# A change to a kernel

A Trainium2 kernel in Tile. Each change is traced through the code before it is run; then its result is given, and at the end why.

## The inputs

From the reference program:

~~~python
D_MODEL = 1024
BATCH = 1
SEQ = 512
DEPTH = 1
CHUNK = 64
D_PLE = 256
D_FF = 2816
D_CONV = 512
CONV_WIDTH = 31
N_HEADS_GLA = 4
D_GLA_K = 256
D_GLA_V = 512
HEAD_K = D_GLA_K // N_HEADS_GLA
HEAD_V = D_GLA_V // N_HEADS_GLA
GATE_RANK = 16
GATE_TAU = 16.0
D_MIX = D_CONV + D_GLA_V
D_IN = 2 * D_CONV + 2 * D_GLA_K + 2 * D_GLA_V + GATE_RANK
EPS = 1e-6
SPLIT_POINTS = (
    D_CONV,
    2 * D_CONV,
    2 * D_CONV + D_GLA_K,
    2 * D_CONV + 2 * D_GLA_K,
    2 * D_CONV + 2 * D_GLA_K + D_GLA_V,
    2 * D_CONV + 2 * D_GLA_K + 2 * D_GLA_V,
)
kernel_name = "hymba_conformer_gla_macaron_block"
_drawn_inputs = setup_inputs
def setup_inputs(seed: int = 0) -> dict:
    key = jax.random.key(seed)
    ks = jax.random.split(key, 24)
    f32 = jnp.float32
    def w(k, shape, fan_in):
        return jax.random.normal(k, shape, f32) * (fan_in ** -0.5)
    def gain(k, shape):
        return 1.0 + 0.05 * jax.random.normal(k, shape, f32)
    def bias(k, shape, scale=0.02):
        return scale * jax.random.normal(k, shape, f32)
    return {
        "x": jax.random.normal(ks[0], (BATCH, SEQ, D_MODEL), f32),
        "p": jax.random.normal(ks[1], (DEPTH, BATCH, SEQ, D_PLE), f32),
        "ffn1_norm": gain(ks[2], (DEPTH, D_MODEL)),
        "ffn1_w_in": w(ks[3], (DEPTH, D_MODEL, 2 * D_FF), D_MODEL),
        "ffn1_w_out": w(ks[4], (DEPTH, D_FF, D_MODEL), D_FF),
        "mix_norm": gain(ks[5], (DEPTH, D_MODEL)),
        "w_in": w(ks[6], (DEPTH, D_MODEL, D_IN), D_MODEL),
        "conv_w": w(ks[7], (DEPTH, CONV_WIDTH, D_CONV), CONV_WIDTH),
        "conv_b": bias(ks[8], (DEPTH, D_CONV)),
        "conv_ln_g": gain(ks[9], (DEPTH, D_CONV)),
        "conv_ln_b": bias(ks[10], (DEPTH, D_CONV)),
        "gate_w_up": w(ks[11], (DEPTH, GATE_RANK, D_GLA_K), GATE_RANK),
        "gate_b": bias(ks[12], (DEPTH, D_GLA_K), 0.1),
        "gla_norm": gain(ks[13], (DEPTH, D_GLA_V)),
        "w_out": w(ks[14], (DEPTH, D_MIX, D_MODEL), D_MIX),
        "ffn2_norm": gain(ks[15], (DEPTH, D_MODEL)),
        "ffn2_w_in": w(ks[16], (DEPTH, D_MODEL, 2 * D_FF), D_MODEL),
        "ffn2_w_out": w(ks[17], (DEPTH, D_FF, D_MODEL), D_FF),
        "ple_norm": gain(ks[18], (DEPTH, D_MODEL)),
        "ple_w_gate": w(ks[19], (DEPTH, D_MODEL, D_MODEL), D_MODEL),
        "ple_w_proj": w(ks[20], (DEPTH, D_PLE, D_MODEL), D_PLE),
        "final_norm": gain(ks[21], (D_MODEL,)),
    }
def setup_inputs(seed=0):
    import zlib
    import numpy as np
    out = dict(_drawn_inputs(seed))
    spreads = {}
    factors = {'conv_b': 4.328,
     'conv_ln_g': 2.813,
     'conv_ln_b': 7.918,
     'gate_b': 4.252,
     'gla_norm': 3.4,
     'ffn2_norm': 3.552,
     'ple_norm': 7.471}
    for name, (base, spread) in spreads.items():
        noise = np.random.default_rng([zlib.crc32(name.encode()), seed]).standard_normal(out[name].shape)
        drawn = base * np.exp(spread * noise) if base else spread * noise
        out[name] = __import__('jax').numpy.asarray(drawn.astype(out[name].dtype))
    for name, factor in factors.items():
        out[name] = (out[name] * factor).astype(out[name].dtype)
    return out
~~~

## The kernel

This version passes the check below. Parts that the changes do not touch are left out, as marked.

~~~python
from contextlib import ExitStack
import concourse.bass as bass
import concourse.tile as tile
from concourse import mybir
from concourse.masks import make_identity
from concourse._compat import with_exitstack
F32 = mybir.dt.float32
F32R = mybir.dt.float32r
I32 = mybir.dt.int32
AF = mybir.ActivationFunctionType
ALU = mybir.AluOpType
PSUM = bass.MemoryType.PSUM
P = 128
SEQ = 512
# ... lines 15 to 22 left out
CH = 64
NCH = SEQ // CH
TB = SEQ // P
# ... lines 26 to 28 left out
HALF = SEQ // 2
CUTS = ((0, 4), (4, 8), (8, 12), (12, 16), (16, 22))
class Ordered:
    def __init__(self, tc, engine):
        self.tc, self.engine, self.on, self.last, self.latest = tc, engine, False, None, None
    def __getattr__(self, name):
        call = getattr(self.engine, name)
        def run(*args, **kwargs):
            inst = call(*args, **kwargs)
            if self.on:
                if self.last is not None:
                    self.behind(inst, self.last)
                self.last = inst
# ... lines 42 to 44 left out
    def behind(self, inst, first):
        self.tc.add_manual_dep(inst.ins, first.ins.name,
# ... lines 47 to 49 left out
def block_kernel(ctx: ExitStack, tc: tile.TileContext, a: dict, out: bass.AP):
    nc = tc.nc
    pe, dve, act, pool = (Ordered(tc, e) for e in (nc.tensor, nc.vector, nc.scalar, nc.gpsimd))
    def in_order(on):
        for e in (pe, dve, act):
            e.on, e.last = on, None
    cp = ctx.enter_context(tc.tile_pool(name="const", bufs=1))
# ... lines 57 to 63 stand in the diff
        return f"{s}_{uid[0]}"
    NA = 20
    NCV = 4
    other = {}
    whole_of = {}
    def bt2(dt=F32R, s="a"):
        t = big.tile([P, 2, SEQ], dt, tag="A", bufs=NA, name=nm(s))
        hi, lo = t[:, 0], t[:, 1]
        whole_of[id(hi)] = hi, t
        return hi, lo
    def bt(dt=F32, s="a"):
        if dt not in other:
            t, other[dt] = bt2(dt, s)
            return t
        return other.pop(dt)
    def cvt(dt=F32, s="cv"):
# ... lines 80 to 104 stand in the diff
    make_identity(nc, ident)
    ones = cp.tile([P, 1], F32, name="ones")
    pool.memset(ones, 1.0)
# ... lines 108 to 111 left out
    nrow = sum(n for _, n in vecs) - 8
    vcols = {}
    def columns(names, n, tile_name, queue):
        row = cp.tile([n, P], F32, name=tile_name + "r")
        col = cp.tile([P, n], F32, name=tile_name)
        r0 = 0
        for name, m in names:
            queue.dma_start(out=row[r0:r0 + m, :], in_=a[name][0].rearrange("(r p) -> r p", p=P))
# ... lines 120 to 122 left out
        def turn():
            ps = aux()
            pe.transpose(ps[:, 0:n], row, ident[:n, :n])
# ... lines 126 to 130 left out
    act.copy(warm, ones)
# ... lines 132 to 134 left out
        for _ in range(zeroed):
            pe.matmul(idle[:, 0:P], zeros, zeros, start=True, stop=True)
        for _ in range(n):
# ... lines 138 to 141 left out
        hi, lo = bt2(s=s) if alloc is bt else (alloc(F32R, s + "H"), alloc(F32R, s + "L"))
# ... lines 143 to 149 left out
        hi, lo = bt2(s=s)
# ... lines 151 to 153 left out
        hi, lo = bt2(s=s)
        act.activation(hi, src, AF.Copy, scale=g)
# ... lines 156 to 159 left out
        return wp.tile([P, 1024], F32, tag="raw", bufs=6, name=nm("wr"))[:, :nk * ncol].rearrange(
            "p (k c) -> p k c", k=nk)
# ... lines 162 to 169 left out
        hi = wp.tile([P, 1024], F32R, tag="wh", bufs=6, name=nm("wh"))
        lo = wp.tile([P, 1024], F32R, tag="wl", bufs=6, name=nm("wl"))
# ... lines 172 to 187 left out
        pe.matmul(ps, wh, xh, start=first, stop=False)
        pe.matmul(ps, wh, xl, start=False, stop=False)
        pe.matmul(ps, wl, xh, start=False, stop=last)
# ... lines 191 to 199 left out
    def rows_of(w, k):
        part, kk = (w[k // 4], k % 4) if isinstance(w, list) else (w, k)
        return part[0][:, kk, :], part[1][:, kk, :]
    def zblock(w, x, mid={}):
        ps = bank()
        for k in range(DC):
            if k in mid:
                mid[k]()
            wh, wl = rows_of(w, k)
            mm3(ps, wh, wl, *x[k], k == 0, k == DC - 1)
        return ps
    def rsqrt_mean(ss, n, w, bufs=3, between=None):
# ... lines 212 to 224 left out
    def spread(col, copy=True):
        ps = aux()
        for j in range(TB):
            pe.transpose(ps[:, j * P:(j + 1) * P], col[:, j:j + 1].to_broadcast([P, P]), ident)
        if not copy:
            return ps
        bc = tmp("bc", bufs=1)
        act.copy(bc, ps)
        return bc
    def colsum(srcs):
        ps = aux()
# ... lines 236 to 243 left out
        t = tmp("cs", 16)[:, :TB]
# ... lines 245 to 247 left out
    class Norm:
        def __init__(self, engine=dve):
            self.engine = engine
            self.acc = bt(s="sqacc")
            self.n = 0
        def add(self, h):
# ... lines 254 to 260 stand in the diff
        def rows(self):
            return rsqrt_mean(colsum([self.acc]), D, TB)
# ... lines 263 to 269 stand in the diff
                end = last and k == ks[-1] and i == 1
                pe.matmul(o, wh[:, k - k0, cs], xh, start=(first and k == ks[0] and i == 0), stop=False, skip_group_check=True)
                pe.matmul(o, wh[:, k - k0, cs], xl, start=False, stop=False, skip_group_check=True)
                pe.matmul(o, wl[:, k - k0, cs], xh, start=False, stop=end, skip_group_check=True)
# ... lines 274 to 285 stand in the diff
    class Right:
        def __init__(self, rows, gname):
            self.rows, self.gname = rows, gname
            self.raw, self.op = {}, {}
# ... lines 290 to 296 stand in the diff
                for jj in range(2):
                    c = 4 * k + 2 * jp + jj
                    act.activation(t[:, jj], hT[c][:, half * HALF:(half + 1) * HALF], AF.Copy, scale=vec(self.gname, c))
        def sums1(self, jp):
            b11, b12 = self.raw[0, 0, jp], self.raw[0, 1, jp]
            sub(b11, b12, b11)
        def sums2(self, jp):
            t1, b12 = self.raw[0, 0, jp], self.raw[0, 1, jp]
            b21, b22 = self.raw[1, 0, jp], self.raw[1, 1, jp]
            sub(b12, b22, b12)
            sub(b22, b22, t1)
            sub(b21, b21, b22)
        def split(self, *names):
            for name in names:
                op = self.op[name] = []
                for jp in range(2):
# ... lines 313 to 332 stand in the diff
            return [go(lambda: self.pieces(0, 0)),
                    go(lambda: self.pieces(1, 0), lambda: self.sums1(0)),
                    go(lambda: self.pieces(0, 1), lambda: self.sums2(0)),
                    go(lambda: self.pieces(1, 1), lambda: self.sums1(1)),
                    go(lambda: self.sums2(1))]
    class Left:
# ... lines 339 to 347 left out
        def tile(self):
            return wp.tile([P, 1024], F32, tag="sm", bufs=2, name=nm("sm")).rearrange("p (k c) -> p k c", k=4)
        def part(self, name, engine=None):
            if name not in self.done:
                self.done[name] = low(self.cut.pop(name, None) or high(getattr(self, name)), engine or dve)
            return self.done[name]
# ... lines 354 to 359 left out
        def s12(self):
            if hasattr(self, "s1"):
                return
            self.s1, self.s2 = self.tile(), self.tile()
# ... lines 364 to 370 left out
        def s4_(self):
            if hasattr(self, "s4"):
                return
            self.s4 = self.a12
            self.sum(self.s4, self.a12, self.s2)
    ffn1_in = a["ffn1_w_in"][0]
    hT = [big.tile([P, SEQ], F32, tag="H", bufs=DC, name=nm("h")) for _ in range(DC)]
    hg, xps, xt, squares = [], [], {}, []
    def load_x(c, n, times=1):
        nt = TB // n
        for h in range(n):
            tile_ = bt(s="x").rearrange("p (t c) -> p t c", t=nt)
            for i in range(times):
                t0, t1 = i * nt // times, (i + 1) * nt // times
                nc.sync.dma_start(out=tile_[:, t0:t1],
                                  in_=a["x"][0, (h * nt + t0) * P:(h * nt + t1) * P, c * P:(c + n) * P]
                                  .rearrange("(t p) c -> p t c", p=P))
            squares.append((tile_, h * nt, nt))
            for i in range(n):
                xt.setdefault(c + i, []).extend(tile_[:, t, i * P:(i + 1) * P] for t in range(nt))
    def turn_x(c, between=None):
        ps = bank()
# ... lines 393 to 399 left out
    def keep_x(c):
        (act.copy if c % 2 else dve.tensor_copy)(hT[c], xps[c])
    ssx = tmp("ssx", 32, bufs=1)
# ... lines 403 to 409 stand in the diff
        dve.tensor_reduce(out=sums[-1][:, t0:t0 + nt], in_=sq, axis=mybir.AxisListType.X, op=ALU.add)
    wraw, wpart = [raw(2, 4 * P) for _ in range(4)], []
    def load_w(k, n, queue=None):
        for i, c0 in enumerate((0, DFF)):
# ... lines 414 to 416 left out
    def split_w(k, n, copy=act.copy, cols=1):
        if k % 2 == 0:
            wpart.append([wp.tile([P, 1024], F32R, tag=t, bufs=6, name=nm(t)).rearrange("p (k c) -> p k c", k=2)
                          for t in ("wh", "wl")])
        hi, lo = (t[:, k % 2:k % 2 + n] for t in wpart[-1])
        src = wraw[k // 2][:, k % 2:k % 2 + n]
        for i in range(cols):
            cs = slice(i * 4 * P // cols, (i + 1) * 4 * P // cols)
            copy(hi[:, :, cs], src[:, :, cs])
        dve.tensor_tensor(out=lo, in0=src, in1=hi.bitcast(F32), op=ALU.subtract)
    def take(k, between):
        wh, wl = (t[:, k % 2] for t in wpart[k // 2])
        xh, xl = hg[k]
        for i, (w, x) in enumerate(((wh, xh), (wl, xh), (wh, xl))):
            for b in (0, 2, 1, 3):
                c0 = (b // 2 + 2 * (b % 2)) * P
                pe.matmul(ps0[b], w[:, c0:c0 + P], x, start=(k == i == 0), stop=(k == DC - 1 and i == 2))
# ... lines 434 to 446 left out
    w1.fetch("a11", "a12")
    made = [columns(vecs[1:], nrow, "vcol", nc.sync), bt(s="cwrow")[0:WIDTH, :],
            bt(s="gwurow")[:, 0:2 * P]]
    nc.sync.dma_start(out=made[1], in_=a["conv_w"][0])
    for i in range(P // RANK):
# ... lines 452 to 458 stand in the diff
    def rows_x():
        ss = tmp("cs", 16)[:, :TB]
        dve.tensor_reduce(out=ss, in_=ssx[:, 0:4 * len(sums)].rearrange("p (i t) -> p t i", t=TB),
                          axis=mybir.AxisListType.X, op=ALU.add)
        mid.append(rsqrt_mean(ss, D, TB, between=lambda: w1.part("a11")))
    for c in range(DC):
        nxt = {0: (1,), 1: (2, 3), 3: (4, 5), 5: (6, 7)}.get(c, ())
# ... lines 466 to 468 left out
        elif c in (3, 5):
# ... lines 470 to 473 left out
        for i in {1: (0, 1), 2: (2,), 3: (3, 4), 4: (5,), 5: (6, 7)}.get(c, ()):
            square_x(i)
        if c == 6:
            rows_x()
            w1.part("a12")
# ... lines 479 to 482 left out
    def constants():
        _, cwrow, gwurow = made
        gwu = cp.tile([P, 2 * P], F32, name="gwu")
        act.copy(gwu, gwurow)
        cw = cp.tile([P, 4 * WIDTH], F32, name="cw")
        ps = aux()
# ... lines 489 to 493 left out
        m1, m2 = (bt(s="m1")[:, 0:4 * CH].rearrange("p (c t) -> p c t", t=CH) for _ in range(2))
# ... lines 495 to 502 left out
        pool.tensor_copy(mask[CH:P], m2[CH:P])
# ... lines 504 to 508 left out
    def drive(units):
        todo = [[] for _ in units]
        for i, (before, _) in enumerate(units):
# ... lines 512 to 514 left out
        for jobs, (_, run) in zip(todo, units):
            for *_, f in sorted(jobs, key=lambda j: (-j[0], j[1])):
# ... lines 517 to 525 left out
    def ffn(w_in, w_out, x, gname, given, first, rsb, hooks, plain, far={}, casts={}, adds=()):
        norm = Norm()
        nhg = []
        got = {}
        npair = DFF // (2 * P)
        start = 1 + len(plain)
# ... lines 532 to 537 stand in the diff
            o = tmp(name)
            dve.tensor_tensor(out=two(o), in0=two(src), in1=row(i), op=ALU.mult)
            return o
        def silu(g):
            s = tmp("s")
            act.activation(s, g, AF.Silu)
# ... lines 544 to 554 stand in the diff
            o = tmp(name)
            dve.tensor_tensor(out=o, in0=ps, in1=got['rsb'], op=ALU.mult)
            return o
        def gated_block(p, s, u, i):
# ... lines 559 to 567 stand in the diff
                p.m = tmp("m", 2 * SEQ, bufs=1).rearrange("p (f c) -> p f c", f=2)
            dve.tensor_tensor(out=p.m[:, :, i * HALF:(i + 1) * HALF], in0=two(u), in1=two(s), op=ALU.mult)
        def act_parts(p):
            c = [c for c, (f0, f1) in enumerate(CUTS) if f0 <= p.f < f1][0]
# ... lines 572 to 583 stand in the diff
                after["m7" if plain else "m5", start] = [gate0] if plain else [lambda: pairs[start + 1].cast("s1", "s3"), gate0]
# ... lines 585 to 604 stand in the diff
            return [lambda: gated(p, s, p.u, 1)]
        def plain_unit(j):
            up, i, k = j // 4, j // 2 % 2, j % 2
            def run(p):
# ... lines 609 to 615 stand in the diff
                for c in range(4):
                    mm3(ps, wh[:, c, cs], wl[:, c, cs], *x.rows[4 * k + c], k == c == 0, k == 1 and c == 3)
                if not k:
                    return []
                if not up:
                    def gate():
                        p.s[i] = silu(scaled(ps, "g1"))
                    return [gate]
                last = [lambda: gated_block(p, p.s[i], scaled(ps, "u1"), i),
                        lambda: act_parts(p) if i else None]
                if i and p is pairs[start - 1]:
                    after["m6", start] = last
                    return []
                return last
            return run
        USES = {"m1": ("a11", m1), "m2": ("a12", m2), "m6": ("s2", m6), "m7": ("s3", m7), "m5": ("s1", m5),
                "m4": ("a22", m4), "m3": ("s4", m3)}
        def unit(kind, i):
            p = pairs[i]
            def go(run):
                left = run(p)
                for f in after.pop((kind, i), ()):
                    f()
                hooks.get((kind, i), lambda *_: None)()
                return left
            if kind[0] == "h":
                j = int(kind[1])
                part, run = (f"a{1 + j // 4}{1 + j % 2}", plain_unit(j)) if j % 4 < 2 else (None, plain_unit(j))
                before = [(9, lambda: p.fetch(part))] if part else []
            else:
                part, run = USES[kind]
                before = []
            if kind in ("m1", "m2"):
                before.append((7, lambda: p.fetch(part)))
            elif kind == "m6":
                before += [(9, lambda: p.fetch("a21", "a22")), (6, p.s12)]
            elif kind in ("m7", "m3"):
                before.append((6, p.s3_ if kind == "m7" else p.s4_))
            if (kind, i) in casts:
                before.append((casts[kind, i], lambda: p.cast(part)))
            if part:
                make = p.add_part if (kind, i) in adds else p.part
                before.append((far.get((kind, i), AHEAD + (kind == "m5")), lambda: make(part)))
            return before, lambda: go(run)
        def second(cut):
            f0, f1 = cut
            last = f1 == CUTS[-1][1]
            kn = f1 - f0
            nk = kn // 2 if last else kn
            ps = {}
            def piece(n, g, begin, final, key=None):
                def get():
                    got[f0, n, g] = load(w_out, f0 + g * nk, nk, n * P, 2 * P)
                def make():
                    got[f0, n, g] = parts(got[f0, n, g])
                def run():
                    left = []
# ... lines 673 to 679 stand in the diff
                            f = f0 + k
                            mm3(ps[n + i], wh[:, kk, cs], wl[:, kk, cs], *pairs[f // 2].acts[f % 2],
                                k == 0, k == kn - 1)
                        if final:
# ... lines 684 to 686 left out
                            if last:
# ... lines 688 to 690 left out
                    if key:
                        hooks.get(key, lambda *_: None)()
# ... lines 693 to 700 left out
                    for h, *_ in left:
                        norm.add(h)
                return [(7, get), (AHEAD, make)], run
            if not last:
                return [piece(n, 0, True, True, ("g2", f0) if n == 0 else None) for n in range(0, DC, 2)]
            return ([piece(n, 0, True, False, ("last", n)) for n in range(0, 6, 2)],
                    [piece(n, 1, False, True, ("rest", n)) for n in range(0, 6, 2)]
                    + [piece(6, 0, True, False, ("rest", 6)), piece(6, 1, False, True, ("rest", 7))])
        units, had = [], set()
        def add(kind, i):
            if 0 <= i < npair and (kind, i) not in had:
                had.add((kind, i))
                units.append(unit(kind, i))
# ... lines 714 to 720 left out
                    due = due[1:]
            if i in cut_of:
                due += second(cut_of[i])
# ... lines 724 to 738 stand in the diff
            units += due[1:2]
            due = due[2:]
            if i in cut_of and i < end:
                due += second(cut_of[i])
        units += half[1:] + rest
        p0 = pairs[0]
        def first_out(norm_of_rows):
            got["rsb"] = norm_of_rows
            for i in range(2):
                s = silu(scaled(first[i][0], "g1"))
                gated_block(p0, s, scaled(first[i][1], "u1"), i)
        late = callable(rsb)
        if not late:
            first_out(rsb)
        opening = ("h0", 1) if plain else ("m1", 1)
# ... lines 754 to 760 stand in the diff
    def sums_hooks(x, names, at):
        h = {}
        for name, key in zip(names, at):
            h[key] = lambda *_, name=name: x.split(name)
        return h
    hooks = sums_hooks(xb, ("t2", "t3", "t1", "t4"), (("h4", 1), ("h5", 1), ("h7", 1), ("m1", 2)))
    w2 = Left(ffn1_in, 4)
    hooks.update({("h0", 1): steps[2], ("h1", 1): steps[3],
                  ("h4", 1): lambda *_: [steps[4](), xb.split("t2")],
                  ("h5", 1): lambda *_: [xb.split("t3"), w2.s12()]})
    hooks.update({("m5", 3): lambda *_: made[0](), ("m5", 4): lambda *_: constants(),
                  ("m4", 10): lambda *_: w_ahead.append(ahead(w_in, D_CONV, 2 * P)),
                  ("last", 4): lambda *_: w_ahead.append(ahead(w_in, 0, 2 * P))})
    FAR = {("h5", 1): 3, ("m1", 2): 3}
    CASTS = {("h5", 1): 4, ("m1", 2): 4}
    ADDS = {("h4", 1), ("m2", 2)}
    hg, norm = ffn(ffn1_in, a["ffn1_w_out"][0], xb, "mix_norm", {0: Left(ffn1_in, 0), 1: w1, 2: w2},
                   (ps0[:2], ps0[2:]), lambda: spread(mid[0]), hooks, (1,), FAR, CASTS, ADDS)
    pool.on = False
# ... lines 780 to 785 left out
    glu, acc, conv = [], [cvt() for _ in range(4)], []
# ... lines 787 to 797 left out
        for _ in range(n):
# ... lines 799 to 851 left out
    ps = bank()
# ... lines 853 to 869 left out
        ps = bank()
        pe.matmul(ps, gwu[:, j * P:(j + 1) * P], glr, start=True, stop=True)
        ab, mn = bt(s="ab"), bt(s="mn")
        act.activation(ab, ps, AF.Abs, bias=vec("gate_b", j))
        act.activation(mn, ps, AF.Relu, bias=nbias[:, j:j + 1], scale=-1.0)
# ... lines 875 to 910 left out
    def end_decay(j):
        ed = bt(s="ed")
        for c in range(NCH):
            cs = slice(c * CH, (c + 1) * CH)
# ... lines 915 to 953 left out
    def tokblock(w, t, mid={}):
        ps = bank()
        ts = slice(t * P, (t + 1) * P)
        i = 0
        for k in range(DC):
            wh, wl = w[k // 2][:2]
            xh, xl = hg[k]
# ... lines 961 to 967 left out
    def scores(j, between):
# ... lines 969 to 974 left out
        for u, (kk, qq) in enumerate(((kneg[j], qdec[j]), (kpos[j], qneg[j]))):
            for c in range(0, NCH, 2):
                for i in range(2):
                    d = slice(i * HK, (i + 1) * HK)
                    for cc in (c, c + 1):
                        s0 = (cc % 2) * CH
                        cs = slice(cc * CH, (cc + 1) * CH)
                        pe.matmul(p4s[i][s0:s0 + CH, u, c // 2, :], kk[d, cs], qq[d, cs], start=True, stop=True)
        hs = [slice(i * CH, (i + 1) * CH) for i in range(2)]
# ... lines 984 to 1002 left out
    def state(j, c):
        st = states[j]
        s4 = st[-1][1] if c % 4 else bt(s="st")
        s = s4[:, (c % 4) * HV:(c % 4 + 1) * HV]
# ... lines 1007 to 1012 left out
        st.append((s, s4))
    ops = []
    so = tmp("so", 16, bufs=1)
# ... lines 1016 to 1018 left out
    def outputs(t2):
        ops.extend([bank(), bank()])
        for t in (2 * t2, 2 * t2 + 1):
            for h in range(4):
                pe.matmul(out_of(t, h), sc[h][:, t, :], vt[t][:, h * HV:(h + 1) * HV],
                          start=(t % 2 == 0 and h < 2), stop=False, skip_group_check=True)
        for t in (2 * t2, 2 * t2 + 1):
            for j in range(2):
                for i in range(2):
                    c = 2 * t + i
                    for h in (2 * j, 2 * j + 1) if c else ():
                        d = slice((h % 2) * HK, (h % 2 + 1) * HK)
# ... lines 1031 to 1037 stand in the diff
    def chain(cs):
        for c in cs:
            for j in range(2):
                state(j, c)
    vt, kdt, wr = [], [], []
    for t in range(TB):
        ps = tokblock(wv, t, {5: lambda: chunk_sums(range(6)),
                             8: lambda: wr.append(high(raw_r[2])),
                             14: lambda: wr.append(high(raw_r[3]))} if t == 3 else {})
# ... lines 1047 to 1050 left out
        elif t == 1:
            taps(4)
        elif t == 2:
# ... lines 1054 to 1061 left out
        act.activation(v, ps, AF.Copy, scale=rs2[:, t:t + 1])
# ... lines 1063 to 1080 left out
    half = [None] * 8
    def part(ps, w, ks, first, last, mid={}):
        for k in ks:
            if k in mid:
                mid[k]()
            (wh, wl), (xh, xl) = rows_of(w, k), mix[k]
            pe.matmul(ps, wh, xh, start=(first and k == ks[0]), stop=False)
            pe.matmul(ps, wl, xh, start=False, stop=False)
            pe.matmul(ps, wh, xl, start=False, stop=(last and k == ks[-1]))
    def first_part(n, w, mid={}):
        ps = bank()
        part(ps, w, range(4, 8), True, False, mid)
        half[n] = (w, ps)
# ... lines 1094 to 1114 left out
        act.activation(r, ps, AF.Silu, scale=rs[:, t:t + 1])
# ... lines 1116 to 1153 left out
        for _ in steps:
# ... lines 1155 to 1168 left out
    for c in range(4):
        dve.tensor_tensor(out=acc[c], in0=acc[c], in1=mub, op=ALU.subtract)
        sq = bt(s="lnsq")
# ... lines 1172 to 1198 left out
    def wout_h(n, ps):
        h = hT[n]
        dve.tensor_tensor(out=h, in0=ps, in1=h, op=ALU.add)
        g, (hi, lo) = vec("ffn2_norm", n), bt2(s="hg")
        act.activation(hi, h, AF.Copy, scale=g)
        sq = norm.acc if n == 0 else bt(s="sq")
# ... lines 1205 to 1216 left out
    w0.part("a12")
    for k in range(4):
        for n in range(3):
            w, ps = half[n]
            wh, wl = rows_of(w, k)
            pe.matmul(ps, wh, mix[k][0], start=False, stop=False)
            pe.matmul(ps, wl, mix[k][0], start=False, stop=False)
        for n in range(3):
            pe.matmul(half[n][1], rows_of(half[n][0], k)[0], mix[k][1], start=False, stop=(k == 3))
    pT = []
    def turn_p(k):
        ps = aux()
        for t in range(TB):
            pe.transpose(ps[:, t * P:(t + 1) * P], ptok[t][:, k * P:(k + 1) * P], ident)
        hi, lo = bt2(s="pT")
        act.copy(hi, ps)
        dve.tensor_tensor(out=lo, in0=ps, in1=hi.bitcast(F32), op=ALU.subtract)
        pT.append((hi, lo))
    for n in range(7):
        if n > 2:
            part(half[n][1], half[n][0], range(0, 4), False, True)
        wout_h(n, half[n][1])
# ... lines 1239 to 1241 left out
    part(half[7][1], half[7][0], range(0, 4), False, True)
    wout_h(7, half[7][1])
    flush()
# ... lines 1245 to 1253 stand in the diff
                mid[k]()
            wh, wl = p.part(f"a{1 + up}{1 + k // 4}")
            mm3(ps, wh[:, k % 4, cs], wl[:, k % 4, cs], *hg[k], k == 0, k == DC - 1)
# ... lines 1257 to 1263 left out
    w2.fetch("a11", "a12")
# ... lines 1265 to 1267 left out
    u0 = plain_block(w0, 1, 0, {4: lambda: mid.append(norm.rows())})
    steps[3]()
    w1.add_part("a11", "a12")
# ... lines 1271 to 1273 left out
    xb.split("t2", "t3")
    w2.add_part("a11")
    w1.add_part("a22")
    w1.part("s2")
    w1.s3_()
    u1_ = plain_block(w0, 1, 1)
    xb.split("t1")
    w1.part("s3")
# ... lines 1282 to 1285 left out
    q11, q21, q12, q22, b11, b21, t2, wproj = ([] for _ in range(8))
# ... lines 1287 to 1289 left out
        for jp in range(2):
            to.append(narrow(tag, bufs, "wq"))
            fetch(to[-1], w_gate, 4 * k + 2 * jp, 2, e * SEQ, SEQ)
    praw, s1, n2, gfin = [], [], [], []
# ... lines 1294 to 1299 left out
        hi, lo = (wp.tile([P, 1024], F32R, tag=t, bufs=6, name=nm(t)).rearrange("p (k c) -> p k c", k=2)
                  for t in ("wh", "wl"))
# ... lines 1302 to 1307 left out
        s1.append(two(bt(s="s1")))
        n2.append(two(bt(s="n2")))
        for jj in range(2):
# ... lines 1311 to 1341 left out
    a11, a12, a21, a22 = of_rows(0, 0), of_rows(1, 0), of_rows(0, 1), of_rows(1, 1)
# ... lines 1343 to 1345 left out
        for jj in range(2):
# ... lines 1347 to 1349 left out
        for jj in range(2):
# ... lines 1351 to 1354 left out
        hi, lo = (two(t) for t in bt2(s="s"))
# ... lines 1356 to 1359 left out
        hi, lo = (two(t) for t in bt2(s="s"))
        for jj in range(2):
# ... lines 1362 to 1366 left out
    def times(ps, x, w, first=False, last=False, blocks=((0, 1),), cols=slice(0, SEQ)):
        for group in blocks:
            for k in range(4):
                xh, xl = x[k]
                wh, wl = (t[:, k % 2, cols] for t in w[k // 2][:2])
                for i in group:
                    ts = slice(i * P, (i + 1) * P)
                    o = ps[i][:, cols]
                    begin, end = first and k == 0, last and k == 3
# ... lines 1376 to 1381 left out
    def inputs(t, e, spare=False):
        wh, wl = wproj[e][:2]
        ts = slice(t * P, (t + 1) * P)
        pq, pt = bank(), aux() if spare else bank()
        for k in range(2):
            xh, xl = pT[k]
# ... lines 1388 to 1393 left out
    def parts_of(t, e, z, pq, pt, c0=0, c1=SEQ, by=act):
        cs = slice(c0, c1)
        first = t not in hf
# ... lines 1397 to 1402 left out
        sg, junk = tmp("s"), tmp("u1")
# ... lines 1404 to 1423 left out
        for _ in parts_of(*args):
# ... lines 1425 to 1435 left out
    def times_root(t):
        _, r, q = roots[t]
# ... lines 1438 to 1442 left out
    def put(t, e, y):
        nc.sync.dma_start(out=out[0, t * P:(t + 1) * P, e * SEQ:(e + 1) * SEQ], in_=y)
# ... lines 1445 to 1452 left out
    def whole(t, e, *args):
        body(t, e, *args)
        root(t)
        newton(t)
# ... lines 1457 to 1464 stand in the diff
        dve.tensor_tensor(out=o, in0=ps, in1=o, op=ALU.add)
        return o
    in_order(False)
# ... lines 1468 to 1472 left out
    x_, y_ = [bank(), bank()], [bank(), bank()]
    times(x_, a11, b11, first=True)
    second_sum(0)
    second_sum(1)
    dve.behind(dve.latest, summed)
    row_sums(1)
# ... lines 1479 to 1485 stand in the diff
    b3 = [added(later_high(t)) for t in t3]
    rs = norm.rows()
    i0 = inputs(0, 0)
    z0 = plus(y_[0], m1[0])
    i1 = inputs(1, 0, True)
    z1 = plus(y_[1], m1[1])
    times(x_, n2_, b2)
# ... lines 1493 to 1495 left out
    for jp in range(2):
        pool.dma_start(out=t2[jp], in_=w_gate[(4 + 2 * jp) * P:(6 + 2 * jp) * P, 0:SEQ]
                       .rearrange("(k p) c -> p k c", p=P), accum_op=ALU.add)
    pool.on = False
# ... lines 1500 to 1502 left out
    b1 = [parts(t1[0])]
    both = tmp("m", 2 * SEQ, bufs=1).rearrange("p (f c) -> p f c", f=2)
    for i in range(2):
        act.copy(both[:, i], x_[i])
    w_ = [bank(), bank()]
    times(w_, s3_, b3, first=True)
    s1_ = split_rows(s1, 0)
    row_last(0)
    b1.append(parts(t1[1]))
    s1_ += split_rows(s1, 1)
    row_last(1)
# ... lines 1514 to 1520 stand in the diff
    i3 = inputs(3, 1, True)
    z3 = plus(w_[1], x5[1])
    times(w_, a22, b4, last=True)
    body(2, 1, z2, *i2)
    body(3, 1, z3, *i3)
    b22 = [added(later_high(t)) for t in q22]
    s4_ = [x for jp in range(2) for x in split_rows(n2, jp)]
    i2 = inputs(2, 0)
    z2 = plus(w_[0], both[:, 0])
    i3 = inputs(3, 0, True)
    z3 = plus(w_[1], both[:, 1])
    whole(2, 0, z2, *i2)
    i0 = inputs(0, 1)
    times(x_, s4_, b22, last=True, blocks=((0,),))
    whole(3, 0, z3, *i3)
    cols = [slice(0, HALF), slice(HALF, SEQ)]
    times(x_, s4_, b22, last=True, blocks=((1,),), cols=cols[0])
    i1 = inputs(1, 1, True)
    for engine in (act, dve):
        engine.on, engine.last = True, None
    t0, t1a = parts_of(0, 1, x_[0], *i0), parts_of(1, 1, x_[1], *i1, 0, HALF, dve)
# ... lines 1542 to 1545 left out
    times(x_, s4_, b22, last=True, blocks=((1,),), cols=cols[1])
# ... lines 1547 to 1551 left out
    body(1, 1, x_[1], *i1, HALF, SEQ, dve)
# ... lines 1553 to 1556 left out
    nh = tmp("nh", 16, bufs=1)[:, 0:1]
    dve.tensor_scalar(nh, ms, -0.5, None, ALU.mult)
    dve.scalar_tensor_tensor(out=q, in0=r, scalar=nh, in1=r, op0=ALU.mult, op1=ALU.mult)
# ... lines 1560 to 1566 stand in the diff
def kernel(**inputs):
    import numpy as np
    import concourse.bacc as bacc
# ... lines 1570 to 1572 left out
    for name in _INS:
        v = np.ascontiguousarray(inputs[name])
        arrays[f"in_{name}"] = v
        aps[name] = nc.dram_tensor(f"in_{name}", v.shape, mybir.dt.from_np(v.dtype), kind="ExternalInput").ap()
    out = nc.dram_tensor("out", (1, SEQ, D), F32, kind="ExternalOutput").ap()
# ... lines 1578 to 1581 left out
~~~

## The check

Each version is built for the chip and then run in the instruction-level simulator with its race detector on. The run must end, and the outputs must be finite and agree with the reference within bounds. A version can fail by a data race, a semaphore race, a deadlock, NaN or inf, wrong values, a read of memory that it has not written, or a refusal by the build. The simulator fills memory that was never written with NaN and refuses most reads of bytes that still belong to an earlier tile. Tile gives a tile its slot at its first write; tiles of one tag take their slots in the order in which the code first writes them, while other ready work may be reordered; a deadlock over slots is found when the kernel is built.

## Change 1, to the kernel above

~~~diff
--- before.py
+++ after.py
@@ -57,7 +57,8 @@
     big = ctx.enter_context(tc.tile_pool(name="big", bufs=1))
     wp = ctx.enter_context(tc.tile_pool(name="w", bufs=1))
     tp = ctx.enter_context(tc.tile_pool(name="tmp", bufs=2))
-    pp = ctx.enter_context(tc.tile_pool(name="ps", bufs=8, space=PSUM))
+    stack, mode = [], [1]
+    ctx.callback(lambda: close_to(0))
     uid = [0]
     def nm(s):
         uid[0] += 1
@@ -80,25 +81,33 @@
         return big.tile([P, SEQ], dt, tag="CV", bufs=NCV, name=nm(s))
     def tmp(s, w=SEQ, dt=F32, bufs=2):
         return tp.tile([P, w], dt, tag=s, bufs=bufs, name=nm(s))
-    wide, turn_no, narrow_only = [None, None], [0], [True]
-    def region(double):
-        if wide[0] != double:
-            if wide[1] is not None:
-                wide[1].close()
-            wide[:] = double, ExitStack()
-            wide.append(wide[1].enter_context(tc.tile_pool(name=nm("pw"), bufs=1, space=PSUM)))
-        return wide[-1]
-    def bank2():
-        return region(True).tile([P, 2, SEQ], F32, tag="mm2", bufs=1, name=nm("pd"))
+    def close_to(n):
+        while len(stack) > n:
+            stack.pop()[1].close()
+    def region(*names):
+        for level, name in enumerate(names):
+            if len(stack) <= level or stack[level][0] != name:
+                close_to(level)
+                es = ExitStack()
+                stack.append((name, es, es.enter_context(tc.tile_pool(name=nm("p" + name), bufs=1, space=PSUM))))
+        return stack[len(names) - 1][2]
+    def psum(pool_, n, shape, tag="mm"):
+        return pool_.tile(shape, F32, tag=tag, bufs=n, name=nm("pd" if len(shape) == 3 else "ps"))
+    def bank():
+        if mode[0] == 0:
+            return psum(region("all"), 7, [P, SEQ])
+        return psum(region("fixed", "singles"), 3, [P, SEQ])
+    def fixed():
+        return psum(region("fixed"), 2, [P, SEQ])
     def spare():
-        return region(False).tile([P, SEQ], F32, tag="mm", bufs=2, name=nm("ps"))
-    def bank():
-        turn_no[0] += 1
-        if not narrow_only[0] and turn_no[0] % 7 in (5, 6):
-            return spare()
-        return pp.tile([P, SEQ], F32, tag="mm", bufs=5, name=nm("ps"))
+        return psum(region("fixed", "singles", "spare"), 2, [P, SEQ])
+    def double(last=False):
+        kind = ("fixed", "doubles" if mode[0] == 2 else "singles", "double")
+        return psum(region(*kind) if last else region(*kind[:2]), 1 if last else 2, [P, 2, SEQ])
     def aux():
-        return pp.tile([P, SEQ], F32, tag="aux", bufs=1, name=nm("ax"))
+        if mode[0] == 2:
+            return fixed()
+        return psum(region("all") if mode[0] == 0 else region("fixed", "singles"), 1, [P, SEQ], "aux")
     zeros = cp.tile([P, P], F32, name="zeros")
     dve.memset(zeros, 0.0)
     ident = cp.tile([P, P], F32, name="ident")
@@ -254,7 +263,7 @@
             if self.n == 0:
                 act.activation(self.acc, h, AF.Square)
             else:
-                sq = tmp("sq", bufs=3)
+                sq = tmp("sq", 2 * SEQ)[:, 0:SEQ]
                 act.activation(sq, h, AF.Square)
                 self.engine.tensor_tensor(out=self.acc, in0=self.acc, in1=sq, op=ALU.add)
             self.n += 1
@@ -263,7 +272,7 @@
     def mul(ps, w, x, first, last, ks=range(4)):
         (wh, wl), k0 = w, ks[0]
         for k in ks:
-            xh, xl = x[k]
+            xh, xl = x[k][:2]
             for i in range(2):
                 cs = slice(i * P, (i + 1) * P)
                 o = ps[:, i * HALF:(i + 1) * HALF]
@@ -274,12 +283,14 @@
     def two(t):
         return t.rearrange("p (k c) -> p k c", k=2)
     def mul2(ps, w, x, first, last):
+        if len(ps.shape) == 2:
+            return mul(ps, w, x, first, last)
         wh, wl = w
         at = [(k, i, slice(i * P, (i + 1) * P)) for k in range(4) for i in range(2)]
         for k, i, cs in at:
-            pe.matmul(two(ps[:, i]), wh[:, k, cs], x[k][0], start=(first and k == 0), stop=False, skip_group_check=True)
+            pe.matmul(two(ps[:, i]), wh[:, k, cs], x[k][2], start=(first and k == 0), stop=False, skip_group_check=True)
         for k, i, cs in at:
-            pe.matmul(ps[:, i, 0:HALF], wl[:, k, cs], x[k][1], start=False, stop=last and k == 3, skip_group_check=True)
+            pe.matmul(ps[:, i, 0:HALF], wl[:, k, cs], x[k][0], start=False, stop=last and k == 3, skip_group_check=True)
     def sub(out, x, y):
         dve.tensor_tensor(out=out, in0=x, in1=y, op=ALU.subtract)
     T_KEYS = {"t2": (1, 1), "t3": (0, 1), "t1": (0, 0), "t4": (1, 0)}
@@ -290,7 +301,9 @@
             for k in range(2):
                 for half in range(2):
                     hs = slice(half * HALF, (half + 1) * HALF)
-                    self.op[f"b{k + 1}{half + 1}"] = [tuple(t[:, hs] for t in rows[4 * k + c]) for c in range(4)]
+                    self.op[f"b{k + 1}{half + 1}"] = [
+                        (*(t[:, hs] for t in rows[4 * k + c]), whole_of[id(rows[4 * k + c][0])][1][:, :, hs])
+                        for c in range(4)]
         def pieces(self, k, jp):
             for half in range(2):
                 t = self.raw[k, half, jp] = two(bt(s="xg"))
@@ -313,20 +326,17 @@
                     src = self.raw.pop((*T_KEYS[name], jp))
                     if name == "t4":
                         for jj in range(2):
-                            hi, lo = self.op["b12"][2 * jp + jj]
+                            hi, lo, _ = self.op["b12"][2 * jp + jj]
                             act.copy(hi, src[:, jj])
                             sub(lo, src[:, jj], hi.bitcast(F32))
-                            op.append((whole_of[id(self.rows[2 * jp + jj][0])][1][:, :, HALF:], hi))
+                            op.append(self.op["b12"][2 * jp + jj])
                         continue
                     pair_ = bt2(s=name)
                     hi, lo = (two(t) for t in pair_)
                     act.copy(hi, src)
                     sub(lo, src, hi.bitcast(F32))
-                    if name == "t3":
-                        whole = whole_of[id(pair_[0])][1]
-                        op += [(whole[:, :, jj * HALF:(jj + 1) * HALF], hi[:, jj]) for jj in range(2)]
-                    else:
-                        op += [(hi[:, jj], lo[:, jj]) for jj in range(2)]
+                    whole = whole_of[id(pair_[0])][1]
+                    op += [(hi[:, jj], lo[:, jj], whole[:, :, jj * HALF:(jj + 1) * HALF]) for jj in range(2)]
         def steps(self):
             def go(*todo):
                 return lambda *_: [f() for f in todo]
@@ -403,7 +413,7 @@
     sums = []
     def square_x(i):
         tile_, t0, nt = squares[i]
-        sq = tmp("sq", bufs=3).rearrange("p (t c) -> p t c", t=nt)
+        sq = tmp("sq", 2 * SEQ)[:, 0:SEQ].rearrange("p (t c) -> p t c", t=nt)
         act.activation(sq, tile_, AF.Square)
         if t0 == 0:
             sums.append(ssx[:, 4 * len(sums):4 * len(sums) + 4])
@@ -452,7 +462,7 @@
         nc.sync.dma_start(out=made[2][i * RANK:(i + 1) * RANK, :], in_=a["gate_w_up"][0])
     turn_x(0, turn_vec)
     warm_up(4)
-    ps0 = [bank(), bank(), spare(), spare()]
+    ps0 = [fixed(), fixed(), spare(), spare()]
     split_w(0, 1, dve.tensor_copy, 2)
     split_x(0)
     mid = []
@@ -532,6 +542,8 @@
         after = {}
         end = npair - 1
         pairs = {i: given.get(i) or Left(w_in, 2 * i) for i in range(npair)}
+        for i, p in pairs.items():
+            p.wide = start + 2 <= i < end
         def row(i):
             return got['rsb'][:, i * HALF:(i + 1) * HALF].unsqueeze(1).to_broadcast([P, 2, HALF])
         def times_row(src, i, name):
@@ -544,11 +556,14 @@
             return s
         def plus(ps, t, i, name):
             o = tmp(name)
-            if len(ps.shape) == 3:
+            if len(ps.shape) == 2:
+                dve.tensor_tensor(out=o, in0=ps, in1=t, op=ALU.add)
+            elif len(t.shape) == 2:
                 dve.tensor_tensor(out=two(o), in0=ps[:, :, 0:HALF], in1=two(t), op=ALU.add)
                 dve.tensor_tensor(out=two(o), in0=ps[:, :, HALF:], in1=two(o), op=ALU.add)
             else:
-                dve.tensor_tensor(out=o, in0=ps, in1=t, op=ALU.add)
+                dve.tensor_tensor(out=t, in0=ps, in1=t, op=ALU.add)
+                dve.tensor_tensor(out=two(o), in0=t[:, :, 0:HALF], in1=t[:, :, HALF:], op=ALU.add)
             dve.tensor_tensor(out=two(o), in0=two(o), in1=row(i), op=ALU.mult)
             return o
         def scaled(ps, name):
@@ -559,9 +574,20 @@
             if not hasattr(p, "m"):
                 p.m = tmp("m", 2 * SEQ, bufs=1).rearrange("p (f c) -> p f c", f=2)
             dve.tensor_tensor(out=p.m[:, i], in0=u, in1=s, op=ALU.mult)
-        def snap(ps, name, **kw):
-            o = tmp(name, **kw)
-            act.copy(o, ps)
+        def snap(ps, name, rest=None):
+            if name == "sq":
+                o = rest if rest is not None else two(tmp(name, 2 * SEQ))
+                if len(ps.shape) == 2 and rest is None:
+                    act.copy(o[:, 0], ps)
+                else:
+                    act.copy(o, ps)
+                return o
+            o = tmp(name, bufs=1)
+            if len(ps.shape) == 3:
+                act.copy(two(o), ps[:, :, 0:HALF])
+                dve.tensor_tensor(out=two(o), in0=ps[:, :, HALF:], in1=two(o), op=ALU.add)
+            else:
+                act.copy(o, ps)
             return o
         def gated(p, s, u, i):
             if not hasattr(p, "m"):
@@ -572,12 +598,15 @@
             to = cvt if c % 2 == 0 and p.f == CUTS[c][0] else bt
             p.acts = [split(p.m[:, f, :], "act", to) for f in range(2)]
         def m1(p):
-            p.x = bank()
-            mul(p.x, p.part("a11"), x.op["b11"], True, False)
-            p.a = snap(p.x, "sq", bufs=3)
+            mode[0] = 2 if p.wide else 1
+            p.x = double() if p.wide else bank()
+            mul2(p.x, p.part("a11"), x.op["b11"], True, False)
+            p.a = p.both = snap(p.x, "sq")
+            if not p.wide:
+                p.a = p.both[:, 0]
         def m2(p):
-            p.y = bank()
-            mul(p.y, p.part("a12"), x.op["b21"], True, True)
+            p.y = double() if p.wide else bank()
+            mul2(p.y, p.part("a12"), x.op["b21"], True, True)
             def gate0():
                 p.s0 = silu(plus(p.y, p.a, 0, "g1"))
             if p is pairs[start]:
@@ -585,20 +614,27 @@
                 return []
             return [gate0]
         def m6(p):
-            mul(p.x, p.part("s2"), x.op["t2"], False, False)
-            p.u2 = snap(p.x, "u2", bufs=1)
+            mul2(p.x, p.part("s2"), x.op["t2"], False, False)
+            p.u2 = snap(p.x, "u2")
         def m7(p):
-            p.w = bank2()
+            p.w = double(True)
             mul2(p.w, p.part("s3"), x.op["t3"], True, False)
         def m5(p):
-            mul(p.x, p.part("s1"), x.op["t1"], False, False)
-            p.u = plus(p.w, snap(p.x, "sq", bufs=3), 1, "u1")
+            mul2(p.x, p.part("s1"), x.op["t1"], False, False)
+            p.u = plus(p.w, snap(p.x, "sq", None if p.wide else p.both[:, 1]), 1, "u1")
         def m4(p):
             mul2(p.w, p.part("a22"), x.op["t4"], False, True)
             gated(p, p.s0, plus(p.w, p.u2, 0, "u1"), 0)
         def m3(p):
-            mul(p.x, p.part("s4"), x.op["b22"], False, True)
-            s = silu(times_row(p.x, 1, "g1"))
+            mul2(p.x, p.part("s4"), x.op["b22"], False, True)
+            if p.wide:
+                o = tmp("g1")
+                act.copy(two(o), p.x[:, :, 0:HALF])
+                dve.tensor_tensor(out=two(o), in0=p.x[:, :, HALF:], in1=two(o), op=ALU.add)
+                dve.tensor_tensor(out=two(o), in0=two(o), in1=row(1), op=ALU.mult)
+                s = silu(o)
+            else:
+                s = silu(times_row(p.x, 1, "g1"))
             if p is pairs[end]:
                 return [lambda: gated(p, s, p.u, 1), lambda: act_parts(p)]
             after["m6", p.f // 2 + 1] = [lambda: act_parts(p)]
@@ -609,7 +645,7 @@
                 if not j:
                     p.g, p.s = {}, {}
                 if not k:
-                    p.x = bank()
+                    p.x = (fixed if j == 6 else bank)()
                 ps = p.x
                 wh, wl = p.part(f"a{1 + up}{1 + k}")
                 cs = slice(i * P, (i + 1) * P)
@@ -673,7 +709,7 @@
                     wh, wl = got.pop((f0, n, g))
                     for i in range(2):
                         if begin:
-                            ps[n + i] = (spare if last and n == 4 else bank)()
+                            ps[n + i] = ({2: bank, 4: spare}.get(n, fixed) if last else fixed)()
                         cs = slice(i * P, (i + 1) * P)
                         for kk in range(nk):
                             k = g * nk + kk
@@ -724,15 +760,16 @@
         for unit_ in (("m1", start), ("m2", start), ("m1", start + 1)):
             add(*unit_)
         for i in range(start, npair):
+            add("m1", i)
+            add("m2", i)
             add("m6", i)
             add("m7", i)
             add("m5", i)
             if i == end:
                 half, rest = second(cut_of[i])
                 units.append(half[0])
-            else:
-                add("m1", i + 1)
-            add("m2", i + 1)
+            elif i == start:
+                add("m2", i + 1)
             units += due[:1]
             add("m4", i)
             add("m3", i)
@@ -754,7 +791,7 @@
         more = hooks.get(opening, lambda *_: None)
         hooks[opening] = lambda *_: (first_out(rsb()) if late else None, act_parts(p0), more())
         drive(units)
-        narrow_only[0], turn_no[0] = False, 0
+        mode[0] = 0
         return nhg, norm
     w_in = a["w_in"][0]
     w_ahead = []
@@ -1031,7 +1068,7 @@
                         pe.matmul(out_of(t, h)[i * CH:(i + 1) * CH], qdec[j][d, c * CH:(c + 1) * CH],
                                   states[j][c][0][d], start=False, stop=(t % 2 == j == 1), skip_group_check=True)
         for t in (2 * t2, 2 * t2 + 1):
-            junk = tmp("sq", bufs=3)
+            junk = tmp("sq", 2 * SEQ)[:, 0:SEQ]
             for h in range(4):
                 act.activation(junk[:, h * HV:(h + 1) * HV], out_of(t, h), AF.Square,
                                accum_out=so[:, 4 * t + h:4 * t + h + 1])
@@ -1245,9 +1282,9 @@
     for sq in squares[1:]:
         dve.tensor_tensor(out=norm.acc, in0=norm.acc, in1=sq, op=ALU.add)
     hg = nhg
-    narrow_only[0] = True
+    mode[0] = 1
     def plain_block(p, up, i, mid={}):
-        ps = (spare if i else bank)()
+        ps = (spare if i else fixed)()
         cs = slice(i * P, (i + 1) * P)
         for k in range(DC):
             if k in mid:
@@ -1457,8 +1494,8 @@
         times_root(t)
         first_half(t, 1 - e)
         second_half(t, e)
-    def kept(ps, name, **kw):
-        o = tmp(name, **kw)
+    def kept(ps, name):
+        o = tmp(name, 2 * SEQ)[:, 0:SEQ]
         act.copy(o, ps)
         return o
     def plus(ps, o):
@@ -1479,7 +1516,7 @@
     t1, t3 = q11, q12
     n2_ = [x for jp in range(2) for x in split_rows(n2, jp)]
     project(0)
-    m1 = [kept(p_, "sq", bufs=3) for p_ in x_]
+    m1 = [kept(p_, "sq") for p_ in x_]
     times(y_, a12, b21, first=True, last=True)
     b2 = [low(later_high(t)) if t is t2[1] else parts(t) for t in t2]
     pool.on, pool.last = True, None
@@ -1514,7 +1551,7 @@
     project(1)
     times(x_, s1_, b1)
     b4 = [low(later_high(t)) for t in t2]
-    x5 = [kept(p_, "sq", bufs=3) for p_ in x_]
+    x5 = [kept(p_, "sq") for p_ in x_]
     squared = act.latest
     i2 = inputs(2, 1)
     z2 = plus(w_[0], x5[0])
@@ -1560,7 +1597,6 @@
     dve.scalar_tensor_tensor(out=q, in0=q, scalar=1.5, in1=r, op0=ALU.add, op1=ALU.mult)
     scaled_out(1, 0, hf[1])
     second_half(1, 1)
-    wide[1].close()
 _INS = ["x", "p", "ffn1_norm", "ffn1_w_in", "ffn1_w_out", "mix_norm", "w_in", "conv_w", "conv_b",
         "conv_ln_g", "conv_ln_b", "gate_w_up", "gate_b", "gla_norm", "w_out", "ffn2_norm",
         "ffn2_w_in", "ffn2_w_out", "ple_norm", "ple_w_gate", "ple_w_proj", "final_norm"]
~~~

### Trace

1. Hunks in order.
 - PSUM: the `pp` pool and `wide` give way to a `stack` of nested pools driven by `mode`. These are "all" (7 mm + 1 aux), "fixed" (2), "singles" (3 mm + 1 aux), "doubles" (2 tiles of two banks), "double" (one of two banks) and "spare" (2).
 - `Norm.add`, `square_x`, `outputs`, `kept`: tag `sq` goes from three 512-wide buffers to two of 1024.
 - `mul` takes `x[k][:2]`; `mul2` indexes `[2]` and `[0]` and handles 2-D outputs.
 - `Right`: every operand becomes (hi, lo, whole).
 - `ps0`, plain unit j=6, second-stage pieces and `plain_block` use `fixed`/`spare`.
 - `p.wide`, `plus`, `snap`, m1 to m3: two-bank products for the middle pairs.
 - Unit order: m1/m2 of a pair now come just before its m6, except for the first two pairs.
 - The final `wide[1].close()` goes; `ctx.callback` closes the stack.

2. Do the pools fit eight banks? "all" is 7+1. "fixed"+"singles" is 2+4, and "spare" or "double" adds 2, giving 8. "fixed"+"doubles"+"double" is 2+4+2 = 8. `region` closes deeper levels only where a name differs, so `region("fixed")` leaves "singles" open. The callback is registered after the SBUF pools, so it unwinds before them. The space is exact and legal.

3. Opening. `ps0 = [fixed(), fixed(), spare(), spare()]` leaves three singles for `turn_x`. Formerly two of five were taken, also leaving three. `first_out` reads all four from the hook on `("h0", 1)`. j=0, 2, 4 take singles and j=6 takes `fixed`, traced after those reads. The "spare" pool closes at the first `double(True)`, in m7 of pair 2, later still.

4. Is the last plain block's `fixed` bank read before others need it? `after["m6", start] = last` runs in the unit m6 of pair 2. The first second-stage piece (`units += due[:1]`) follows m5 of pair 2. It waits on a read already traced, so no cycle forms.

5. Unit order, ffn1 (start 2, end 10): m1 2, m2 2, m1 3, m6 2, m7 2, m5 2, m2 3, piece, m4 2, m3 2, piece, m6 3 and on. Singles: x2, y2, x3, then y3 is the fourth. y2 is read by gate0, hung on `"m7"` of the start pair, before m2 3. With no plain pair it hangs on `"m5"`, still before. y3 takes that slot.

6. Middle trip, pair 4: `p.wide` holds for 4 to 9. m1 sets mode 2 and `double()` closes "singles" and "double". Could a read of x3, y3 or w3 still be untraced? m4 3 consumes `p.s0`, hence y3, and w3; m3 3 reads x3 at once. All precede m1 4. x4 and y4 fill the two doubles and w4 is the last pair of banks. For pair 5, x5 takes y4's slot (gate0 precedes m4 4), and y5 takes x4's after m3 4.

7. Last trip, pair 10: m1 sets mode 1 and reopens "singles" after m3 9. half[0] holds both `fixed` banks until the rest piece n=0. Would a leftover `due` piece want `fixed` meanwhile and deadlock? Four pieces per cut are used at two per pair: with a cut joined at its last pair, cut (0,4) goes in i=2,3, (4,8) in 4,5, (8,12) in 6,7 and (12,16) in 8,9. The building of `cut_of` is left out, but the printed `due += second(cut_of[i])` fits this, and `due` is empty at 10. Then n=2 takes two of three singles, n=4 takes spare (w10 read in m4), and n=6 takes fixed after n=0's final trip.

8. `aux()` in mode 2 shares `fixed`. The hook `("m5", 4)` runs `constants`, which uses `aux`. Pieces finish under `if final:` before that hook; the three lines there are left out, though the text places them ahead of the key hook. A `bank()` in mode 2 would close "doubles"; no printed hook of the wide units calls it.

9. Arithmetic of `mul2`. The first loop writes wh·hi into columns 0–255 and wh·lo into 256–511 of bank i, through `x[k][2]` = `whole[:, :, hs]`, a 512-column moving operand. The second adds wl·hi through `x[k][0]` into 0–255. The halves sum to the three-term product. At k=0 the start matmul covers the bank's 512 columns, so the PSUM page's rule that `first_mm` clears the whole bank harms nothing: each i has its own bank.

10. Who makes element [2]? `whole_of[id(rows[..][0])]` needs each row's hi from `bt2`; both row makers seen (`act.activation(hi, src, ...)` after `bt2`, and `wout_h`) use it. `whole_of` keeps hi alive, so ids cannot repeat. t4 overwrites b12's hi and lo and appends that same triple, whose whole is `[:, :, HALF:]`, as before.

11. Shapes in `snap` and `plus`. Narrow: `p.both` is [P,2,512]; m1 writes `[:, 0]`, m5 writes `[:, 1]` through `rest`, and both are read only there. In `plus(p.w, ...)` t is 2-D, the middle branch. Wide: t is [P,2,512], `t = ps + t` in place, then its halves are added into `two(o)`. Each VectorE instruction has one PSUM input. The ScalarE copy spans two banks; the Trainium skill's advanced-details page says TRN2 can read several PSUM banks in one instruction. u2 and m3 sum the halves the same way. `p.a` is used only by gate0, so the in-place write spoils nothing.

12. `sq` slots: both2 and both3 fill two; both2 ends in m5 2, both3 in m5 3. a4 takes the first free slot, m5 4's copy the second; a4 ends at gate0. In the tail, m1's two tiles become z0 and z1 in place, and x5 needs both freed rather than one. Their consumers lie in left-out lines before `x5`, most naturally `body` calls, since the `aux` bank of `i1` is wanted again by `i3`. This is not fully visible.

13. Mode 0: formerly 5 banks plus turns 5 and 6 of every 7 on spare; now 7 of one tag. The rotation depth is the same. At `plain_block`, `fixed()` closes "all" after `wout_h(7, ...)` and `flush()`.

14. SBUF: `sq` grows from 6 to 8 KiB per partition. The total cannot be formed from the printed lines.

15. Weighing. No printed line yields a fault. Residual risks are 2 KiB of SBUF, the tail's `sq` reuse (a deadlock if z1 is consumed late), and hidden PSUM calls across a pool change. The riskiest new access is the two-bank doubles replacing live singles at m1 of pair 4; m3 of pair 3, reading `p.x` at once, closes it. The forecast is a pass.

Verdict before the run: it passes the check (chance of passing: 77 in 100).

### Result

The version passed the check.

## Why change 1 passed

A near version deadlocked:

~~~text
DeadlockException: Deadlock detected!
Tile wr_260_1484 (needed by I-1485, InstDMACopy from kernel.py::172) is waiting for a slot of tag 'raw' of pool 'w' (bufs=6); all of that tag's slots are held by wr_192_1065, wr_225_1283, wr_229_1307, wr_230_1309, wr_231_1311, wr_239_1347.
Tile act_238_1344 (needed by I-1345, InstTensorCopy from kernel.py::37) is waiting for a slot of tag 'A' of pool 'big' (bufs=20); all of that tag's slots are held by act_190_1059, act_191_1062, act_237_1341, cwrow_23_151, hg_34_186, hg_36_208, hg_41_238, hg_42_241, hg_50_295, hg_51_298, hg_59_350, hg_60_353, sqacc_74_420, t1_126_639, t1_127_642, t2_110_565, t2_111_568, t3_116_593, t3_117_596, u2_236_1339.
[cut]
~~~

From that version to this one:

~~~diff
--- before.py
+++ after.py
@@ -575,10 +575,18 @@
                 p.m = tmp("m", 2 * SEQ, bufs=1).rearrange("p (f c) -> p f c", f=2)
             dve.tensor_tensor(out=p.m[:, i], in0=u, in1=s, op=ALU.mult)
-        def snap(ps, name):
+        def snap(ps, name, rest=None):
+            if name == "sq":
+                o = rest if rest is not None else two(tmp(name, 2 * SEQ))
+                if len(ps.shape) == 2 and rest is None:
+                    act.copy(o[:, 0], ps)
+                else:
+                    act.copy(o, ps)
+                return o
+            o = tmp(name, bufs=1)
             if len(ps.shape) == 3:
-                o = two(tmp(name, 2 * SEQ)) if name == "sq" else big.tile([P, 2, SEQ], F32, tag="A", bufs=NA, name=nm(name))
+                act.copy(two(o), ps[:, :, 0:HALF])
+                dve.tensor_tensor(out=two(o), in0=ps[:, :, HALF:], in1=two(o), op=ALU.add)
             else:
-                o = tmp(name, 2 * SEQ)[:, 0:SEQ] if name == "sq" else tmp(name, bufs=1)
-            act.copy(o, ps)
+                act.copy(o, ps)
             return o
         def gated(p, s, u, i):
@@ -594,5 +602,7 @@
             p.x = double() if p.wide else bank()
             mul2(p.x, p.part("a11"), x.op["b11"], True, False)
-            p.a = snap(p.x, "sq")
+            p.a = p.both = snap(p.x, "sq")
+            if not p.wide:
+                p.a = p.both[:, 0]
         def m2(p):
             p.y = double() if p.wide else bank()
@@ -612,5 +622,5 @@
         def m5(p):
             mul2(p.x, p.part("s1"), x.op["t1"], False, False)
-            p.u = plus(p.w, snap(p.x, "sq"), 1, "u1")
+            p.u = plus(p.w, snap(p.x, "sq", None if p.wide else p.both[:, 1]), 1, "u1")
         def m4(p):
             mul2(p.w, p.part("a22"), x.op["t4"], False, True)
~~~

The easiest place to break is the copy of m6's product, which must live from `p.u2 = snap(p.x, "u2")` until m4 reads it. For a wide pair it now covers two PSUM banks. The line that keeps it right is `o = tmp(name, bufs=1)`, with the halves folded by `in0=ps[:, :, HALF:], in1=two(o)` into 512 columns. It has its own tag `u2`, and the unit order puts m4 of a pair before m6 of the next, so one buffer is enough.

The near version kept all 1024 columns in `big.tile([P, 2, SEQ], F32, tag="A", bufs=NA, ...)`. The message lists 20 holders of tag `A`, and `u2_236_1339` is one. `act_238_1344` waits there.

The cycle is likely this: `after["m6", ...]` runs `act_parts` of the previous pair just after u2 is written. It gets `act_237_1341` but no slot for the next tile. u2's release needs m4, which lies behind that work in the order imposed by `Ordered`. The message names waits and holders, not these edges. The `raw` wait is likely a consequence.

The deciding rule, from the code and the message, is that tag `A` has 20 slots and, with u2 holding one of them past `act_parts`, none was left for the second tile that `act_parts` writes. The build found the cycle, so nothing reached a chip. The pass itself says nothing about a chip run.

The trace in hindsight. The forecast was right. The PSUM work in steps 5 to 7 and the shapes in step 11 carried the verdict. Step 11 saw that u2 is folded, but no step counted tag `A` or followed u2 from m6 to m4, so the place where the near version broke was passed over.

Steps 7, 8 and 12 rested partly on left-out lines: the building of `cut_of`, the lines under `if final:`, and the readers of z0 and z1. The pass settles, for the checker, the doubts left open: the extra 2 KiB for `sq`, the tail's reuse of its two buffers, and hidden PSUM calls across a pool change.

To carry over. When a change widens a temporary to two banks, check which tag holds it and list that tag's live tiles from its first write to its last read, including the tiles that deferred work such as `act_parts` allocates in between. Here folding it into its own one-buffer tag kept it out of a full tag `A`.
